# A change to a kernel

A Trainium2 kernel in Tile. Each change is traced through the code before it is run; then its result is given, and at the end why.

## The inputs

From the reference program:

~~~python
D_MODEL = 1024
BATCH = 1
SEQ = 2048
DEPTH = 1
DEC_BATCH = 8
DEC_SEQ = 4
PAST_LEN = 16384
PAGE_SIZE = 128
D_MIX = D_MODEL
GLA_HEADS = 4
GLA_DV = (D_MIX // 2) // GLA_HEADS
GLA_DK = GLA_DV // 2
GLA_KW = GLA_HEADS * GLA_DK
GLA_VW = GLA_HEADS * GLA_DV
GLA_GATE_RANK = 16
GLA_GATE_TAU = 16.0
SSD_INNER = D_MIX - GLA_VW
SSD_HEAD_DIM = 64
SSD_HEADS = SSD_INNER // SSD_HEAD_DIM
SSD_GROUPS = 2
SSD_STATE = 128
SSD_CONV = 4
SSD_CONV_CH = SSD_INNER + 2 * SSD_GROUPS * SSD_STATE
CHUNK = 64
MEM_LEN = 256
XA_HEADS = 4
XA_HEAD_DIM = D_MODEL // XA_HEADS
D_FF = -(-8 * D_MODEL // (3 * 256)) * 256
IN_SIZES = (GLA_KW, GLA_KW, GLA_VW, GLA_VW, GLA_GATE_RANK, SSD_INNER, SSD_CONV_CH, SSD_HEADS)
IN_COLS = sum(IN_SIZES)
EPS = 1e-6
kernel_name = 'hymba_gla_ssd_xmem_step'
~~~

The reference program's inputs, by name, type and shape:

~~~text
x_prompt: float32 [1, 2048, 1024]
x_sample: float32 [8, 4, 1024]
mem_prompt: float32 [1, 256, 1024]
state_gla: float32 [1, 8, 4, 64, 128]
state_ssm: float32 [1, 8, 8, 64, 128]
state_conv: float32 [1, 8, 3, 1024]
cache_mem_k: float32 [1, 8, 256, 4, 256]
cache_mem_v: float32 [1, 8, 256, 4, 256]
ln_mix_pre: float32 [1, 1024]
ln_mix_post: float32 [1, 1024]
w_in: float32 [1, 1024, 3096]
gla_gate_w2: float32 [1, 16, 256]
gla_gate_b: float32 [1, 256]
gla_norm_w: float32 [1, 128]
ssd_conv_w: float32 [1, 4, 1024]
ssd_conv_b: float32 [1, 1024]
ssd_dt_bias: float32 [1, 8]
ssd_A_log: float32 [1, 8]
ssd_D: float32 [1, 8]
ssd_norm_w: float32 [1, 512]
w_out: float32 [1, 1024, 1024]
ln_xa_pre: float32 [1, 1024]
ln_xa_post: float32 [1, 1024]
mem_norm_w: float32 [1, 1024]
w_xq: float32 [1, 1024, 1024]
w_xk: float32 [1, 1024, 1024]
w_xv: float32 [1, 1024, 1024]
w_xo: float32 [1, 1024, 1024]
ln_ffn_pre: float32 [1, 1024]
ln_ffn_post: float32 [1, 1024]
w_gate: float32 [1, 1024, 2816]
w_up: float32 [1, 1024, 2816]
w_down: float32 [1, 2816, 1024]
~~~

## The kernel

This version passes the check below. Parts that the changes do not touch are left out, as marked.

~~~python
from collections import deque
from contextlib import ExitStack
import numpy as np
import concourse.bass as bass
import concourse.tile as tile
from concourse import mybir
from concourse._compat import with_exitstack
from concourse.masks import make_identity
F32 = mybir.dt.float32
F32R = mybir.dt.float32r
I32 = mybir.dt.int32
# ... lines 12 to 17 stand in the diff
BT = 512
CH = 128
NS = 32
NR = 8
FF = 2816
FT = FF // P
EPS = 1e-6
MEM = 256
AHEAD = 40
COLS = dict(gmix=KT, gxa=KT, gff=KT, gmem=KT, gate_b=2, glaw=1, convw=32, convb=8, dtb=8, alog=8, Dh=8, D=4, ssd_w=4)
def f(ap):
    return ap.bitcast(F32)
@with_exitstack
def hymba_kernel(ctx: ExitStack, tc: tile.TileContext, a: dict, o: dict, dbg: dict | None = None):
# ... lines 32 to 36 left out
    const = ctx.enter_context(tc.tile_pool(name="const", bufs=1))
    sctx = ctx.enter_context(ExitStack())
    samp = sctx.enter_context(tc.tile_pool(name="samp", bufs=1, side="right"))
    small = ctx.enter_context(tc.tile_pool(name="small", bufs=4))
    wctx = ctx.enter_context(ExitStack())
    wp = wctx.enter_context(tc.tile_pool(name="wp", bufs=2))
# ... lines 43 to 45 left out
    def mxt():
        return mx.tile([P, 512], F32, name="mx")
    def acct():
        return acc.tile([P, 512], F32, name="acc")
    side, back = deque(), deque()
    def step(q):
        while q:
            try:
                next(q[0])
                return
            except StopIteration:
                q.popleft()
    def drain(q):
        while q:
            step(q)
    NJ = seq // 256
    mixT = tc.dram_tile([NJ, P, 2048], F32, name="mixT")
    def cload(name, shape, src, eng=None):
# ... lines 64 to 66 left out
    ident = const.tile([P, P], F32, name="ident")
# ... lines 68 to 81 left out
    gmix, gxa, gff, gmem, gate_b, glaw, convb, dtb, alog, Dh, Dw, ssdw = (
        cv[n] for n in ("gmix", "gxa", "gff", "gmem", "gate_b", "glaw", "convb", "dtb", "alog", "Dh", "D", "ssd_w"))
    convw = cv["convw"].rearrange("p (i j) -> p i j", j=4)
    last = [None]
    def wload(src, pieces=1, pool=None, raws=None):
        raw = (raws or wp).tile([P, 1024], F32, name="wraw", bufs=2)
        nc.sync.dma_start(out=raw, in_=src)
        hi, lo = ((pool or wp).tile([P, 1024], F32R, name=n, bufs=1 if pool else 3) for n in ("whi", "wlo"))
        w = 1024 // pieces
        with tc.high_priority(offset=AHEAD):
# ... lines 92 to 96 left out
    def three(ps, wh, wl, ah, al, start, stop, more=False):
        nc.tensor.matmul(ps, lhsT=wh, rhs=ah, start=start, stop=False, skip_group_check=more)
        nc.tensor.matmul(ps, lhsT=wh, rhs=al, start=False, stop=False, skip_group_check=more)
        nc.tensor.matmul(ps, lhsT=wl, rhs=ah, start=False, stop=stop, skip_group_check=more)
    def rstd_of(ss, n, width, rows=P, cols=1):
        ms = small.tile([P, 8], F32, name="ms")
        nc.vector.tensor_scalar(ms[:rows, :cols], ss, 1.0 / width, EPS, op0=ALU.mult, op1=ALU.add)
        rs = small.tile([P, 8], F32, name=n)
        nc.gpsimd.tensor_tensor(out=rs[:rows, :cols], in0=ms[:rows, :cols], in1=nhalf[:rows, :cols], op=ALU.pow)
        return rs
# ... lines 107 to 117 left out
        nc.scalar.activation(e, e, AF.Exp, scale=-1.0)
# ... lines 119 to 131 left out
        for j, ps in enumerate(pss):
            nc.scalar.activation(t[:, j], ps[:, 0:w], AF.Abs, bias=gate_b[:, j:j + 1])
            nc.vector.tensor_scalar(out[:, j], ps[:, 0:w], gate_b[:, j:j + 1], 0.0, op0=ALU.add, op1=ALU.min)
        nc.scalar.activation(t, t, AF.Exp, scale=-1.0)
        nc.scalar.activation(t, t, AF.Ln, bias=1.0)
# ... lines 137 to 145 left out
    pa1 = lctx.enter_context(tc.tile_pool(name="pa1", bufs=1, reuse_waits="tile"))
    actx = ExitStack()
    def right_pool(name):
        return actx.enter_context(tc.tile_pool(name=name, bufs=1, side="right", reuse_waits="tile"))
# ... lines 150 to 157 left out
    nxt = deque()
# ... lines 159 to 166 left out
            sss = small.tile([P, 8], F32, name="ss")
# ... lines 168 to 176 left out
        ss = small.tile([P, 8], F32, name="ss")
# ... lines 178 to 191 left out
        rs = rstd_of(ss[:, 0:4], "rs", D, cols=4)
        if has_s:
            nc.vector.tensor_copy(rcol[:, 0:4], rs[:, 0:4])
        ps = mxt()
# ... lines 196 to 211 left out
        sx = None
        if has_s:
            sx = pa1.tile([P, 8, NS], F32, name="sx")
# ... lines 215 to 223 left out
        for kt in range(KT):
# ... lines 225 to 244 left out
    for _ in tokens(0):
# ... lines 246 to 276 left out
    def memory():
      with ExitStack() as mctx:
        pm = mctx.enter_context(tc.tile_pool(name="pm", bufs=1, side="right"))
# ... lines 280 to 284 left out
        def load(q):
            r = mt_([P, 2, MEM], "memr", bufs=2)
            nc.scalar.dma_start(out=r, in_=a["memT"][q * 2 * P:(q + 1) * 2 * P].rearrange("(k p) m -> p k m", p=P))
            raws.append(r)
        def parts(q):
            r = raws[q]
            for k in range(2):
                kt = 2 * q + k
                nc.scalar.activation(mh[:, kt], r[:, k], AF.Copy, scale=gmem[:, kt:kt + 1])
                nc.vector.scalar_tensor_tensor(ml[:, kt], r[:, k], gmem[:, kt:kt + 1], f(mh)[:, kt], op0=ALU.mult, op1=ALU.subtract)
# ... lines 295 to 297 left out
        order = mctx.enter_context(ExitStack())
        order.enter_context(tc.issue_after(last[0].ins))
        ss = mt_([P, 2], "mss")
# ... lines 301 to 310 left out
        rs = rstd_of(ss[:, 0:2], "rs", D, cols=2)
        ps = mxt()
# ... lines 313 to 391 left out
    def block(b):
# ... lines 393 to 395 left out
        xh, xl, sx = xst.pop(b)
# ... lines 397 to 402 left out
        def pieces(pss):
            if has_s:
                return [(pss[0][:, 0:272], 0, 272, False), (pss[1][:, 0:240], 272, 512, False), (pss[1][:, 240:272], 0, 32, True)]
            return [(pss[0], 0, 512, False)]
# ... lines 407 to 454 left out
        for pp, lo, hi, of_s in fm_narrow(12):
# ... lines 456 to 462 left out
        drain(side)
# ... lines 464 to 499 left out
        bb = pa.tile([P, 4, BT], F32, name="bd")
# ... lines 501 to 561 left out
        drain(side)
# ... lines 563 to 565 left out
        if has_s:
            side.append(s_turn(s_z, psv, pa.tile([P, 512], F32, name="xdt")[:NS]))
            drain(back)
# ... lines 569 to 578 left out
        def turned(first, c, y):
            ps = mxt()
            for j in range(4):
                nc.tensor.transpose(ps[:, j * P:(j + 1) * P], y[:, j * P:(j + 1) * P], ident)
            if c % 2 == 0:
                mts[first] = pa2.tile([P, 2, 4, CH], F32, name="mt", bufs=2)
            m = mts[first][:, c % 2]
            if first:
                for j in range(4):
                    nc.scalar.activation(m[:, j], ps[:, j * P:(j + 1) * P], AF.Copy, scale=ssdw[:, j:j + 1])
            else:
                nc.scalar.activation(m, ps.rearrange("p (j t) -> p j t", t=CH), AF.Copy, scale=glaw)
            if c % 2 == 1:
                nc.scalar.dma_start(out=mixT[b * (NCH // 2) + c // 2].rearrange("p (h k t) -> p h k t", h=2, t=CH)[:, :, first:first + 4], in_=mts[first])
# ... lines 593 to 650 left out
            ss = small.tile([P, 8], F32, name="ss")
# ... lines 652 to 674 left out
        pg, psv = tm(1)
# ... lines 676 to 712 left out
        drain(side)
        if b + 1 < NB:
            drain(nxt)
# ... lines 716 to 755 left out
            ss = small.tile([P, 8], F32, name="ss")
# ... lines 757 to 770 left out
    drain(back)
# ... lines 772 to 781 left out
    hX = tc.dram_tile([seq, D], F32, name="hX")
    hXs = tc.dram_tile([NS, D], F32, name="hXs")
    sm2 = {}
    def sample_mixer():
      mixS, rsel, rmk = (sm2[n] for n in ("mixS", "rsel", "rmk"))
      with ExitStack() as mctx:
        pm = mctx.enter_context(tc.tile_pool(name="sm", bufs=1, side="right", reuse_waits="tile"))
# ... lines 789 to 1002 left out
            ss = small.tile([P, 8], F32, name="ss")
# ... lines 1004 to 1031 left out
    def residual(parts, ss, rows, xs, of=None):
        st = small.tile([P, 8], F32, name="st", bufs=2)
        nc.vector.tensor_tensor(st[:rows, 0:1], ss[:rows, 0:1], ss[:rows, 1:2], op=ALU.add)
        rs = rstd_of(st[:rows, 0:1], "rs", D, rows=rows)
        for m, x, s in zip(parts, xs, of or parts):
            nc.vector.scalar_tensor_tensor(m[:rows], s[:rows], rs[:rows, 0:1], x[:rows], op0=ALU.mult, op1=ALU.add)
# ... lines 1038 to 1041 left out
    half = lambda t: [t[:, 0:512], t[:, 512:1024]]
# ... lines 1043 to 1062 left out
        ps = mxt()
        for kt in range(KT):
# ... lines 1065 to 1073 left out
    def samples():
        nonlocal ps_
        yield from sample_mixer()
        with tc.tile_pool(name="ps", bufs=1, side="right", reuse_waits="tile") as ps_:
            for st in (s_mix, s_query, s_attend, s_out):
                yield from st()
    def s_mix():
        m = ps_.tile([NS, D], F32, name="s_h")
        ss = small.tile([P, 8], F32, name="s_sq", bufs=1)
# ... lines 1083 to 1087 left out
        ss = small.tile([P, 8], F32, name="ss")
        nc.scalar.activation(hn, m, AF.Square, accum_out=ss[:NS, 0:1])
        rs = rstd_of(ss[:NS, 0:1], "rs", D, rows=NS)
# ... lines 1091 to 1101 left out
    def s_attend():
        q = sv["qT"]
        psc = mxt()
        for r in range(NR):
            qm = ps_.tile([P, KT, NS], F32, name="sqm", bufs=1)
            nc.vector.tensor_tensor(qm, q, sm2["rmk"][:, r].rearrange("p s t -> p (s t)").unsqueeze(1).broadcast_to([P, KT, NS]), op=ALU.mult)
            for kt in range(KT):
                hd = kt // 2
# ... lines 1110 to 1116 left out
        nm = small.tile([P, 8], F32, name="nm")
        sm = small.tile([P, 8], F32, name="sm")
# ... lines 1119 to 1124 left out
        ps = mxt()
        for mt in range(2):
            nc.tensor.transpose(ps[:, mt * P:(mt + 1) * P], p[:, mt * P:(mt + 1) * P], ident)
        pT = ps_.tile([P, 8, NS], F32, name="spT", bufs=1)
# ... lines 1129 to 1144 left out
        ps = mxt()
# ... lines 1146 to 1153 left out
        ss = small.tile([P, 8], F32, name="s_sq", bufs=1)
# ... lines 1155 to 1162 left out
    accA = ctx.enter_context(tc.tile_pool(name="accA", bufs=2, space=PSUM))
    accB = ctx.enter_context(tc.tile_pool(name="accB", bufs=1, space=PSUM))
    accC = ctx.enter_context(tc.tile_pool(name="accC", bufs=1, space=PSUM))
    pf, praw, pst = (ctx.enter_context(tc.tile_pool(name=n, bufs=1, reuse_waits="tile")) for n in ("pf", "praw", "pst"))
    rctx, xctx = (ctx.enter_context(ExitStack()) for _ in range(2))
# ... lines 1168 to 1174 stand in the diff
        for g in list(posts):
            try:
                next(g)
            except StopIteration:
                posts.remove(g)
    NU = FT // 2
    xp = tc.dram_tile([7, NJ, P, 512], F32, name="xp")
    xps = tc.dram_tile([7, P, 2 * NS], F32, name="xps")
    xq = tc.dram_tile([NJ, P, 2048], F32, name="xq")
    pT = tc.dram_tile([NJ, P, 2048], F32, name="pT")
    aT = tc.dram_tile([NJ, P, NU, 512], F32, name="aT")
    wT = tc.dram_tile([4, P, NU, 512], F32, name="wT")
    yp = tc.dram_tile([NJ, P, 2048], F32, name="yp")
    BLOCKS = [list(range(j, min(j + 3, NJ))) for j in range(0, NJ, 3)]
    PARTS = [(0, 2), (2, 3), (5, 3), (8, 3)]
    AT = {"C11": 0, "C12": 1, "C21": 2, "C22": 3}
# ... lines 1191 to 1196 stand in the diff
        nc.vector.tensor_tensor(b(t, 1), b(b2, 1), b(t, 0), op=ALU.subtract)
        yield
        nc.vector.tensor_tensor(b(b2, 0), b(b2, 1), b(b2, 0), op=ALU.subtract)
        nc.vector.tensor_tensor(b(b1, 1), b(b1, 1), b(t, 1), op=ALU.subtract)
    def pieces(w, b1, b2, t, dst):
        def put(i, t, at):
            nc.gpsimd.dma_start(out=dst(i), in_=t[:, at * w:(at + 1) * w])
        put(0, b1, 0)
        put(1, b1, 1)
        put(5, b2, 1)
        for _ in sums(w, b1, b2, t):
            put(3, t, 0)
            put(2, t, 1)
            yield
        put(4, b2, 0)
        put(6, b1, 1)
    def sample_chunk():
# ... lines 1214 to 1232 stand in the diff
    def weight_sums(src, dst, u):
        b1, b2, t = (stage() for _ in range(3))
        for n, b in enumerate((b1, b2)):
            nc.sync.dma_start(out=b, in_=src(n))
        yield
        yield
        for _ in sums(512, b1, b2, t):
            nc.gpsimd.dma_start(out=dst[0][:, u], in_=t[:, 0:512])
            nc.gpsimd.dma_start(out=dst[1][:, u], in_=t[:, 512:1024])
            yield
# ... lines 1243 to 1329 stand in the diff
        srcs = [wd(0, 0), wd(0, 1), ts(1), ts(0), ts(2), wd(1, 1), ts(3)]
        def part(i, k0, k1):
# ... lines 1332 to 1341 stand in the diff
        ws = NS // 2 if blk == len(BLOCKS) - 1 else 0
        w = n * P + ws
        by = lambda r: r[:, 0:4 * w].rearrange("p (k w) -> p k w", w=w)
        def part(i, n0, n1):
# ... lines 1346 to 1412 stand in the diff
    def rows(j, m):
        return slice((2 * j + m) * P, (2 * j + m + 1) * P)
    def add_rows(t, src):
        nc.gpsimd.dma_start(out=t, in_=src, accum_op=ALU.add)
    def rstd_rows(ss):
        st = small.tile([P, 8], F32, name="sq3", bufs=4)
        nc.vector.tensor_tensor(st[:, 0:1], ss[:, 0:1], ss[:, 1:2], op=ALU.add)
        return rstd_of(st[:, 0:1], "rs", D)
    def scaled(y, rs, ga):
        nc.vector.scalar_tensor_tensor(y, y, rs[:, 0:1], ga, op0=ALU.mult, op1=ALU.mult)
    def pause(n):
# ... lines 1424 to 1434 stand in the diff
            if name in KEEP or name == "C21":
                nc.scalar.copy(t, ps)
            else:
                nc.vector.tensor_tensor(t, ps, t, op=ALU.add)
# ... lines 1439 to 1513 stand in the diff
            if i not in sg:
                sg[i] = pg.tile([P, 384], F32, name="sg", bufs=5)
            t = sg[i][:, 0:w]
            if name in KEEP:
                nc.scalar.copy(t, ps[:, 0:w])
            elif name == "C21":
# ... lines 1520 to 1526 stand in the diff
        js = BLOCKS[blk]
        n = len(js)
        og = pg.tile([P, 1536], F32, name="og")[:, 0:n * 512].rearrange("p (j q c) -> p j q c", q=4, c=P)
        by = lambda x: x[:, 0:n * P].rearrange("p (j c) -> p j c", c=P)
        def ev(name, ps):
            if name in KEEP:
                t = t3[KEEP[name]] = pg.tile([P, 384], F32, name="t", bufs=3)
                nc.scalar.copy(t[:, 0:w], ps[:, 0:w])
                return
            i = AT[name]
            s = sg[i]
            t = ps
            if name != "C21":
                t = t3[name]
                nc.vector.tensor_tensor(t[:, 0:w], ps[:, 0:w], t[:, 0:w], op=ALU.add)
            nc.vector.tensor_tensor(og[:, :, i], by(t), by(s), op=ALU.mult)
            if w > n * P:
                nc.vector.tensor_tensor(s_f[:, 2 * u + i // 2, i % 2], t[:, n * P:w], s[:, n * P:w], op=ALU.mult)
# ... lines 1545 to 1594 stand in the diff
        ss = small.tile([P, 8], F32, name="s_sq", bufs=1)
        ws = deque()
        def load(i):
            if i < 2 * FT:
                n, kt = divmod(i, FT)
                w = pd.tile([P, 512], F32, name="w", bufs=3)
                nc.sync.dma_start(out=w, in_=a["w_down"][n, kt // 2, :, (kt % 2) * 512:(kt % 2 + 1) * 512])
                ws.append(w)
# ... lines 1603 to 1605 left out
        for n in range(2):
            ps = mxt()
            for kt in range(FT):
                load(n * FT + kt + 2)
                g0 = (kt % 4) * 32
                nc.tensor.matmul(ps[g0:g0 + 32], lhsT=s_f[:, kt].rearrange("p h t -> p (h t)"), rhs=ws.popleft(),
                                 start=kt < 4, stop=kt >= FT - 4, tile_position=(0, g0))
# ... lines 1613 to 1632 stand in the diff
            return res_g(i)
# ... lines 1634 to 1647 stand in the diff
        rate[:] = RATES[kind]
        if kind == "o":
            gain_row(px, "ln_mix_post")
            for u in range(4):
                aux.append(weight_sums(lambda n, u=u: flat2(wqk)[n, u], wX[1], u))
        if kind == "s":
            for u in range(4):
                aux.append(weight_sums(lambda n, u=u: flat2(wvo)[n, u], wX[2], u))
        if kind == "v":
            gain_row(px, "ln_xa_post")
        if kind == "g":
            if i == 0:
                pg = fctx.enter_context(tc.tile_pool(name="pg", bufs=1, reuse_waits="tile"))
            for u in range(NU):
# ... lines 1662 to 1673 stand in the diff
        samp2 = ctx.enter_context(tc.tile_pool(name="samp2", bufs=1, side="right", reuse_waits="tile"))
        sm2["mixS"] = samp2.tile([P, 8, NS], F32, name="mixS")
        sm2["rsel"] = samp2.tile([NS, NR], F32, name="rsel")
        sm2["rmk"] = samp2.tile([P, NR, NR, 4], F32, name="rmk")
        s_f = samp2.tile([P, FT, 2, NS // 2], F32, name="s_f")
# ... lines 1679 to 1758 stand in the diff
def _tm(w):
    k, n = w.shape
    return np.ascontiguousarray(w.reshape(k // 256, 2, P, n // 512, 512).transpose(3, 0, 2, 1, 4)).reshape(n // 512, k // 256, P, 1024)
def _quads(w):
# ... lines 1763 to 1810 left out
def kernel(**inputs):
# ... lines 1812 to 1826 left out
    got = r.results[0]
    return tuple(np.ascontiguousarray(t) for t in unlay({n: got[f"out_{n}_dram"] for n in outs}, seq))
~~~

## The check

Each version is built for the chip and then run in the instruction-level simulator with its race detector on. The run must end, and the outputs must be finite and agree with the reference within bounds. A version can fail by a data race, a semaphore race, a deadlock, NaN or inf, wrong values, a read of memory that it has not written, or a refusal by the build. The simulator fills memory that was never written with NaN and refuses most reads of bytes that still belong to an earlier tile. Tile gives a tile its slot at its first write; tiles of one tag take their slots in the order in which the code first writes them, while other ready work may be reordered; a deadlock over slots is found when the kernel is built. The race detector takes semaphore waits and drains, with what follows from them, as order. Queue order serves between TensorE's matmuls and transposes, except in the row-tile case below; on another engine it does not order a compute instruction's write after an earlier compute instruction's read, whatever the distance. It also counts as data races, when nothing orders them, two engines on one PSUM bank and 32-partition quadrant, reads included; two matmuls from different row tiles of one tiling mode into one bank and quadrant; and two Pool instructions in which different Q7 cores both read or both write the same 16 partitions, the cores being counted from each operand's start partition. A wait on an engine's compute instruction covers its earlier compute instructions. Most reads of SBUF or PSUM bytes last written under another tensor's name are refused, padding included.

## Change 1, to the kernel above

~~~diff
--- before.py
+++ after.py
@@ -12,6 +12,7 @@
 AF = mybir.ActivationFunctionType
 ALU = mybir.AluOpType
 PSUM = bass.MemoryType.PSUM
+ENGINES = {getattr(mybir.EngineType, n) for n in ("PE", "DVE", "Activation", "Pool", "SP")}
 P = 128
 D = 1024
 KT = D // P
@@ -1168,7 +1169,6 @@
     rp = rctx.enter_context(tc.tile_pool(name="rx", bufs=1, reuse_waits="tile"))
     px = xctx.enter_context(tc.tile_pool(name="px", bufs=1, side="right", reuse_waits="tile"))
     RW = 2048
-    YB = 6
     pg = pd = samp2 = s_f = None
     posts = []
     def tick():
@@ -1191,6 +1191,21 @@
     KEEP = {"p0": "C11", "p2": "C12", "p3": "C22"}
     def stage():
         return pst.tile([P, 1024], F32, name="st", bufs=3)
+    chain, seen = {}, [None]
+    def pin(loose=False):
+        traced = nc.cur_bb.bb.instructions
+        k = len(traced)
+        new = []
+        while k and traced[k - 1] is not seen[0]:
+            k -= 1
+            new.append(traced[k])
+        for i in reversed(new):
+            if loose or i.engine not in ENGINES or not i.name.startswith("I-"):
+                continue
+            if i.engine in chain:
+                tc.add_manual_dep(i, chain[i.engine], mybir.DependencyInfo(mybir.DependencyClass.NoSync, mybir.DependencyReason.DATA), reason="order of issue")
+            chain[i.engine] = i.name
+        seen[0] = traced[len(traced) - 1]
     def sums(w, b1, b2, t):
         b = lambda t, i: t[:, i * w:(i + 1) * w]
         nc.vector.tensor_tensor(b(t, 0), b(b2, 0), b(b1, 0), op=ALU.subtract)
@@ -1214,19 +1229,25 @@
         cw = NS // 2
         w = 4 * cw
         t = [stage() for _ in range(3)]
+        hs = []
         for half in range(2):
-            h = pg.tile([P, D], F32, name="h")
+            h = pg.tile([P, D], F32, name="h", bufs=1)
             nc.sync.dma_start(out=h[:cw], in_=hXs[half * cw:(half + 1) * cw])
+            yield
+            yield
             ss = small.tile([P, 8], F32, name="ss")
             for n in range(2):
                 junk = mxt()
                 nc.scalar.activation(junk[:cw], h[:cw, n * 512:(n + 1) * 512], AF.Square, accum_out=ss[:cw, n:n + 1])
             nc.vector.tensor_tensor(ss[:cw, 2:3], ss[:cw, 0:1], ss[:cw, 1:2], op=ALU.add)
             rs = rstd_of(ss[:cw, 2:3], "rs", D, rows=cw)
+            yield
             nc.vector.tensor_scalar(h[:cw], h[:cw], rs[:cw, 0:1], None, op0=ALU.mult)
+            yield
             ps = mxt()
             for kt in range(KT):
                 nc.tensor.transpose(ps[:, kt * cw:(kt + 1) * cw], h[:cw, kt * P:(kt + 1) * P], ident[:cw, :cw])
+            yield
             nc.vector.tensor_tensor(t[half][:, 0:2 * w].rearrange("p (k t) -> p k t", t=cw), ps[:, 0:2 * w].rearrange("p (k t) -> p k t", t=cw),
                                     gff.unsqueeze(2).broadcast_to([P, KT, cw]), op=ALU.mult)
         yield from pieces(w, *t, lambda i: xps[i])
@@ -1243,87 +1264,91 @@
         nc.gpsimd.dma_start(out=dst[2][:, u], in_=b2[:, 0:512])
         nc.gpsimd.dma_start(out=dst[3][:, u], in_=b1[:, 512:1024])
         yield
-    def unit(got, src, n):
-        w = n * P
-        raw = praw.tile([P, 2048], F32, name="raw", bufs=2)
-        q = src(raw)
-        t = {}
-        def op(out, x, y, o):
-            t[out] = pf.tile([P, 512], F32, name="sum", bufs=2)[:, 0:w].rearrange("p (k c) -> p k c", c=P)
+    TURN = [0, 1, 3, 2, 5, 4, 6]
+    class Unit:
+        def __init__(self, src, n):
+            self.w = n * P
+            self.q = src(praw.tile([P, 2048], F32, name="raw", bufs=2))
+            self.t, self.got = {}, {}
+        def op(self, out, x, y, o):
+            t, q = self.t, self.q
+            t[out] = pf.tile([P, 512], F32, name="sum", bufs=2)[:, 0:self.w].rearrange("p (k c) -> p k c", c=P)
             x, y = (q[i] if isinstance(i, int) else t[i] for i in (x, y))
             nc.vector.tensor_tensor(t[out], x, y, op=o)
-        def parts(v):
+        def hi(self, i):
+            if i == 1:
+                self.op("S1", 2, 3, ALU.add)
+            if i == 3:
+                self.op("S2", "S1", 0, ALU.subtract)
+            if i == 2:
+                self.op("S4", 1, "S2", ALU.subtract)
+            if i == 5:
+                self.op("S3", 0, 2, ALU.subtract)
+            v = {0: self.q[0], 1: self.q[1], 6: self.q[3]}
+            v = v[i] if i in v else self.t[{3: "S1", 2: "S2", 5: "S4", 4: "S3"}[i]]
+            w = self.w
             s = pf.tile([P, 1024], F32R, name="s", bufs=4)
             hi, lo = s[:, 0:w], s[:, 512:512 + w]
             h3, l3 = (x.rearrange("p (k c) -> p k c", c=P) for x in (hi, lo))
             nc.scalar.activation(h3, v, AF.Copy)
-            nc.vector.tensor_tensor(l3, v, f(h3), op=ALU.subtract)
-            got.append((hi, lo))
-        yield
-        op("S1", 2, 3, ALU.add)
-        parts(q[0])
-        yield
-        op("S2", "S1", 0, ALU.subtract)
-        parts(q[1])
-        yield
-        parts(t["S2"])
-        yield
-        parts(t["S1"])
-        op("S4", 1, "S2", ALU.subtract)
-        yield
-        op("S3", 0, 2, ALU.subtract)
-        parts(t["S3"])
-        yield
-        parts(t["S4"])
-        yield
-        parts(q[3])
-        yield
-    def unit_x(got, src, j):
+            self.got[i] = hi, lo
+            return lambda: nc.vector.tensor_tensor(l3, v, f(h3), op=ALU.subtract)
+    def unit_x(src, j):
         def load(raw):
             nc.sync.dma_start(out=raw, in_=src[j])
             v = raw.rearrange("p (h u e t) -> p h u e t", h=2, e=2, t=P)
             return [v[:, i // 2, :, i % 2] for i in range(4)]
-        return unit(got, load, 4)
-    def unit_g(got, u, m):
+        return Unit(load, 4)
+    def unit_g(u, m):
         def load(raw):
             nc.sync.dma_start(out=raw, in_=a["w_gu"][m, u].rearrange("p q c -> p (q c)"))
             return [raw[:, i * 512:(i + 1) * 512].rearrange("p (k c) -> p k c", c=P) for i in range(4)]
-        return unit(got, load, 4)
-    def unit_d(got, p, j):
+        return Unit(load, 4)
+    def unit_d(p, j):
         u0, n = PARTS[p]
         def load(raw):
             r = raw[:, 0:n * 512]
             nc.sync.dma_start(out=r, in_=aT[j][:, u0:u0 + n].rearrange("p u c -> p (u c)"))
             v = r.rearrange("p (u e h t) -> p u e h t", e=2, h=2, t=P)
             return [v[:, :, i % 2, i // 2] for i in range(4)]
-        return unit(got, load, n)
-    res = [None] * 7
-    made = [0]
-    ring = [7, None]
-    def room():
-        k = made[0] % ring[0]
-        made[0] += 1
-        return (ring[1] if k == 7 else rp).tile([P, 2 * RW], F32R, name=f"r{k}")
-    def residents(loads):
-        flat = [(i, ld) for i in range(7) for ld in loads[i]]
-        q = deque()
-        def ld(k):
-            if k < len(flat):
-                q.append(flat[k][1](stage()))
-        for k in range(3):
-            ld(k)
-        yield
-        for k, (i, _) in enumerate(flat):
-            if k == 0 or flat[k - 1][0] != i:
-                r = room()
-                hi, lo = r[:, 0:RW], r[:, RW:2 * RW]
-            for v, at in q.popleft():
-                nc.scalar.activation(at(hi), v, AF.Copy)
-                nc.vector.tensor_tensor(at(lo), v, f(at(hi)), op=ALU.subtract)
-            ld(k + 3)
-            if k + 1 == len(flat) or flat[k + 1][0] != i:
-                res[i] = hi, lo
-                yield
+        return Unit(load, n)
+    made, ring = [0], [7, None]
+    inside, spent = {}, set()
+    class Pieces:
+        def __init__(self, k, loads):
+            self.k, self.at, self.full = k, {}, set()
+            self.flat = [(i, n + 1 == len(loads[i]), ld) for i in TURN for n, ld in enumerate(loads[i])]
+            self.n, self.lo, self.q = 0, None, deque()
+        def load(self):
+            n = self.n + len(self.q)
+            if n < len(self.flat):
+                self.q.append(self.flat[n][2](stage()))
+        def smaller(self):
+            if self.lo:
+                self.lo()
+                self.lo = None
+                i, end, _ = self.flat[self.n - 1]
+                if end:
+                    self.full.add(i)
+                self.load()
+        def step(self):
+            self.smaller()
+            if self.n == len(self.flat):
+                return
+            i, _, _ = self.flat[self.n]
+            if i not in self.at:
+                k = made[0] % ring[0]
+                if k in inside and inside[k] not in spent:
+                    return
+                made[0] += 1
+                inside[k] = self.k, i
+                r = (ring[1] if k == 7 else rp).tile([P, 2 * RW], F32R, name=f"r{k}")
+                self.at[i] = r[:, 0:RW], r[:, RW:2 * RW]
+            v, at = self.q.popleft()
+            hi, l = (at(r) for r in self.at[i])
+            nc.scalar.activation(hi, v, AF.Copy)
+            self.lo = lambda: nc.vector.tensor_tensor(l, v, f(hi), op=ALU.subtract)
+            self.n += 1
     def res_w(w, t, u0, n):
         wd = lambda h, e: w[h, u0:u0 + n, :, e * 512:(e + 1) * 512].rearrange("u p c -> p u c")
         ts = lambda i: t[i][:, u0:u0 + n]
@@ -1332,10 +1357,10 @@
             def load(t):
                 v = t[:, 0:(k1 - k0) * 512]
                 nc.sync.dma_start(out=v.rearrange("p (k c) -> p k c", c=512), in_=srcs[i][:, k0:k1])
-                return [(v, lambda r: r[:, k0 * 512:k1 * 512])]
+                return v, lambda r: r[:, k0 * 512:k1 * 512]
             return load
         cuts = [(0, 2), (2, n)] if n > 2 else [(0, n)]
-        return residents([[part(i, *c) for c in cuts] for i in range(7)]), 512
+        return [[part(i, *c) for c in cuts] for i in range(7)], 512
     def res_g(blk):
         js = BLOCKS[blk]
         n = len(js)
@@ -1346,67 +1371,18 @@
             def load(t):
                 v = t[:, 0:(n1 - n0) * 512]
                 nc.sync.dma_start(out=v.rearrange("p (j c) -> p j c", c=512), in_=xp[i, js[n0]:js[n0] + n1 - n0].rearrange("j p c -> p j c"))
-                return [(v.rearrange("p (j k c) -> p k j c", k=4, c=P), lambda r: by(r)[:, :, n0 * P:n1 * P].rearrange("p k (j c) -> p k j c", c=P))]
+                return v.rearrange("p (j k c) -> p k j c", k=4, c=P), lambda r: by(r)[:, :, n0 * P:n1 * P].rearrange("p k (j c) -> p k j c", c=P)
             return load
         def sample_part(i):
             def load(t):
                 v = t[:, 0:4 * ws]
                 nc.sync.dma_start(out=v, in_=xps[i])
-                return [(v.rearrange("p (k c) -> p k c", c=ws), lambda r: by(r)[:, :, n * P:w])]
+                return v.rearrange("p (k c) -> p k c", c=ws), lambda r: by(r)[:, :, n * P:w]
             return load
         cuts = [(0, 2), (2, n)] if n > 2 else [(0, n)]
-        return residents([[part(i, *c) for c in cuts] + ([sample_part(i)] if ws else []) for i in range(7)]), w
-    tail = [None]
-    rate, due = [0, 0], [0, 0]
-    aux = deque()
-    def group(got, n, w, ev, nxt_):
-        def product(ps, i, start, rs):
-            (sh, sl), (rh, rl) = got[i], rs[i]
-            for k in range(n):
-                ks, c = slice(k * P, (k + 1) * P), slice(k * w, (k + 1) * w)
-                three(ps[:, 0:w], sh[:, ks], sl[:, ks], rh[:, c], rl[:, c], start and k == 0, k == n - 1, not start)
-        def after():
-            for q in nxt_:
-                step(q)
-            tick()
-            for i, q in enumerate((back, aux)):
-                due[i] += rate[i]
-                while due[i] >= 10:
-                    due[i] -= 10
-                    step(q)
-        A = accA.tile([P, 512], F32, name="accA")
-        product(A, 0, True, res)
-        ev("p0", A)
-        after()
-        if tail[0]:
-            tail[0]()
-        B = accB.tile([P, 512], F32, name="accB")
-        product(B, 1, True, res)
-        ev("C11", B)
-        after()
-        product(A, 2, False, res)
-        ev("p2", A)
-        after()
-        C = accC.tile([P, 512], F32, name="accC")
-        product(C, 3, True, res)
-        ev("p3", C)
-        after()
-        product(A, 4, False, res)
-        ev("C22", A)
-        after()
-        product(C, 5, False, res)
-        ev("C12", C)
-        after()
-        mine = list(res)
-        def last(between=None):
-            product(A, 6, False, mine)
-            if between:
-                between()
-            ev("C21", A)
-            after()
-            tail[0] = None
-        tail[0] = last
+        return [[part(i, *c) for c in cuts] + ([sample_part(i)] if ws else []) for i in range(7)], w
     gain = {}
+    later = []
     def gain_row(pool, src):
         gain[src] = pool.tile([P, D], F32, name="ga")
         nc.sync.dma_start(out=gain[src], in_=a[src].broadcast_to([P, D]))
@@ -1424,11 +1400,11 @@
         for _ in range(n):
             yield
     def quads(j, post, squares):
-        y, ss = {}, {}
+        y, ss, both = {}, {}, {}
         def ev(name, ps):
             m, n = divmod(AT[KEEP.get(name, name)], 2)
             if m not in y:
-                y[m] = px.tile([P, D], F32, name="y", bufs=YB)
+                y[m] = px.tile([P, D], F32, name="y", bufs=4)
                 if squares:
                     ss[m] = small.tile([P, 8], F32, name="sq2", bufs=8)
             t = half(y[m])[n]
@@ -1439,75 +1415,78 @@
             if name in KEEP:
                 return
             if squares:
-                nc.scalar.activation(mxt() if name == "C22" else ps, t, AF.Square, accum_out=ss[m][:, n:n + 1])
+                later.append(lambda: nc.scalar.activation(mxt(), t, AF.Square, accum_out=ss[m][:, n:n + 1]))
             if name in ("C12", "C21"):
-                posts.append(post(j, m, y, ss))
+                posts.append(post(j, m, y[m], ss.get(m), both))
         return ev
-    def turned_to(src, dst, by=None):
+    def turned(u, by=None):
+        ps = [mxt(), mxt()]
+        for kt in range(KT):
+            nc.tensor.transpose(ps[kt // 4][:, kt % 4 * P:(kt % 4 + 1) * P], u[:, kt * P:(kt + 1) * P], ident)
         for n in range(2):
-            ps = mxt()
-            for kk in range(4):
-                kt = 4 * n + kk
-                nc.tensor.transpose(ps[:, kk * P:(kk + 1) * P], src[:, kt * P:(kt + 1) * P], ident)
-            d = half(dst)[n]
+            d = half(u)[n]
             if by is None:
-                nc.scalar.copy(d, ps)
+                nc.scalar.copy(d, ps[n])
             elif n == 0:
                 for kk in range(4):
-                    nc.scalar.activation(d[:, kk * P:(kk + 1) * P], ps[:, kk * P:(kk + 1) * P], AF.Copy, scale=by[:, kk:kk + 1])
+                    nc.scalar.activation(d[:, kk * P:(kk + 1) * P], ps[n][:, kk * P:(kk + 1) * P], AF.Copy, scale=by[:, kk:kk + 1])
             else:
-                nc.vector.tensor_tensor(d.rearrange("p (k t) -> p k t", t=P), ps.rearrange("p (k t) -> p k t", t=P),
+                nc.vector.tensor_tensor(d.rearrange("p (k t) -> p k t", t=P), ps[n].rearrange("p (k t) -> p k t", t=P),
                                         by[:, 4:8].unsqueeze(2).broadcast_to([P, 4, P]), op=ALU.mult)
     def after_rows(j, m, y, ss, ga, x):
+        yield
+        yield
         rs = rstd_rows(ss)
         yield
         scaled(y, rs, gain[ga])
         add_rows(y, x[rows(j, m)])
         yield from pause(4)
         nc.gpsimd.dma_start(out=hX[rows(j, m)], in_=y)
-        u = px.tile([P, D], F32, name="u", bufs=2)
+        u = px.tile([P, D], F32, name="u", bufs=4)
         s2 = small.tile([P, 8], F32, name="ss")
         nc.scalar.activation(u, y, AF.Square, accum_out=s2[:, 0:1])
+        yield
         rs = rstd_of(s2[:, 0:1], "rs", D)
         yield
         nc.scalar.activation(u, y, AF.Copy, scale=rs[:, 0:1])
         yield
-        yield
         return u
-    def after_mix(j, m, y, ss):
-        u = yield from after_rows(j, m, y[m], ss[m], "ln_mix_post", a["x"])
-        turned_to(u, y[m])
-        yield
-        nc.gpsimd.dma_start(out=xq[j][:, m * D:(m + 1) * D], in_=y[m])
-    def after_scores(j, m, y, _):
-        y = y[m]
+    def after_mix(j, m, y, ss, _):
+        u = yield from after_rows(j, m, y, ss, "ln_mix_post", a["x"])
+        turned(u)
+        yield
+        nc.gpsimd.dma_start(out=xq[j][:, m * D:(m + 1) * D], in_=u)
+    def after_scores(j, m, y, *_):
         yv = y.rearrange("p (h m) -> p h m", m=MEM)
         sm = small.tile([P, 8], F32, name="sm")
         nm = small.tile([P, 8], F32, name="nm")
+        yield
         nc.vector.tensor_reduce(nm[:, 0:4], yv, axis=mybir.AxisListType.X, op=ALU.max, negate=True)
-        yield
-        for hd in range(4):
-            nc.scalar.activation(yv[:, hd], yv[:, hd], AF.Exp, bias=nm[:, hd:hd + 1], accum_out=sm[:, hd:hd + 1])
+        for h0 in (0, 2):
+            yield
+            for hd in (h0, h0 + 1):
+                nc.scalar.activation(yv[:, hd], yv[:, hd], AF.Exp, bias=nm[:, hd:hd + 1], accum_out=sm[:, hd:hd + 1])
         yield
         nc.vector.reciprocal(sm[:, 0:4], sm[:, 0:4])
-        u = px.tile([P, D], F32, name="u", bufs=2)
-        for hd in range(4):
+        u = px.tile([P, D], F32, name="u", bufs=4)
+        for hd in (1, 3, 0, 2):
             t = u[:, hd * MEM:(hd + 1) * MEM]
             if hd % 2:
+                nc.vector.tensor_scalar(t, yv[:, hd], sm[:, hd:hd + 1], None, op0=ALU.mult)
+            else:
                 nc.scalar.activation(t, yv[:, hd], AF.Copy, scale=sm[:, hd:hd + 1])
-            else:
-                nc.vector.tensor_scalar(t, yv[:, hd], sm[:, hd:hd + 1], None, op0=ALU.mult)
-        yield
-        yield
-        turned_to(u, y)
-        yield
-        nc.gpsimd.dma_start(out=pT[j][:, m * D:(m + 1) * D], in_=y)
-    def after_values(j, m, y, ss):
-        u = yield from after_rows(j, m, y[m], ss[m], "ln_xa_post", hX)
-        turned_to(u, y[m], gff)
+        yield
+        yield
+        turned(u)
+        yield
+        nc.gpsimd.dma_start(out=pT[j][:, m * D:(m + 1) * D], in_=u)
+    def after_values(j, m, y, ss, both):
+        u = yield from after_rows(j, m, y, ss, "ln_xa_post", hX)
+        turned(u, gff)
+        both[m] = u
         if m:
             yield
-            yield from pieces(512, y[0], y[1], px.tile([P, D], F32, name="u", bufs=2), lambda i: xp[i, j])
+            yield from pieces(512, both[0], u, stage(), lambda i: xp[i, j])
     def evac_gate(sg, w):
         def ev(name, ps):
             i = AT[KEEP.get(name, name)]
@@ -1520,7 +1499,7 @@
                 nc.scalar.activation(t, ps[:, 0:w], AF.Silu)
             else:
                 nc.vector.tensor_tensor(t, ps[:, 0:w], t, op=ALU.add)
-                nc.scalar.activation(t, t, AF.Silu)
+                later.append(lambda: nc.scalar.activation(t, t, AF.Silu))
         return ev
     def evac_up(sg, w, blk, u):
         t3 = {}
@@ -1545,50 +1524,48 @@
             if name == "C21":
                 nc.gpsimd.dma_start(out=aT[js[0]:js[0] + n, :, u].rearrange("j p c -> p j c"), in_=og.rearrange("p j q c -> p j (q c)"))
         return ev
-    def after_last(j, m, y):
+    def after_down(j, m, y):
         add_rows(y, yp[j][:, m * D:(m + 1) * D])
-        yield from pause(5)
+        yield from pause(6)
         ss = small.tile([P, 8], F32, name="sq2", bufs=8)
         for n in range(2):
             nc.scalar.activation(mxt(), half(y)[n], AF.Square, accum_out=ss[:, n:n + 1])
+        yield
         rs = rstd_rows(ss)
         yield
         scaled(y, rs, gain["ln_ffn_post"])
         add_rows(y, hX[rows(j, m)])
         yield from pause(5)
         nc.gpsimd.dma_start(out=o["y"][rows(j, m)], in_=y)
-    def evac_d(p, j):
-        y = pd.tile([P, 2048], F32, name="y", bufs=4)
+    def evac_d(p, j, z, h):
+        y = {}
         final = p == len(PARTS) - 1
-        last = final and j == NJ - 1
-        if last:
-            ss = [small.tile([P, 8], F32, name="sq2", bufs=8) for _ in range(2)]
-            hs = pd.tile([P, 2048], F32, name="y", bufs=4)
-            nc.sync.dma_start(out=y, in_=yp[j])
-            nc.sync.dma_start(out=hs.rearrange("p (m c) -> p m c", m=2), in_=hX[2 * j * P:(2 * j + 2) * P].rearrange("(m p) c -> p m c", p=P))
+        ss = [small.tile([P, 8], F32, name="sq2", bufs=8) for _ in range(2)] if z else None
         def ev(name, ps):
-            i = AT[KEEP.get(name, name)]
-            t = y[:, i * 512:(i + 1) * 512]
-            if not last and (name in KEEP or name == "C21"):
-                nc.scalar.copy(t, ps)
+            m, n = divmod(AT[KEEP.get(name, name)], 2)
+            if m not in y:
+                y[m] = pd.tile([P, D], F32, name="y", bufs=7)
+            t = half(y[m])[n]
+            if name in KEEP or name == "C21":
+                if z:
+                    nc.vector.tensor_tensor(t, ps, half(z[m])[n], op=ALU.add)
+                else:
+                    nc.scalar.copy(t, ps)
             else:
                 nc.vector.tensor_tensor(t, ps, t, op=ALU.add)
             if name in KEEP:
                 return
-            if last:
-                m, n = divmod(i, 2)
+            if z:
                 nc.scalar.activation(mxt() if name == "C22" else ps, t, AF.Square, accum_out=ss[m][:, n:n + 1])
                 nc.vector.tensor_tensor(t, t, half(gain["ln_ffn_post"])[n], op=ALU.mult)
-                if name in ("C12", "C21"):
-                    r = y[:, m * D:(m + 1) * D]
-                    residual([r], ss[m], P, [hs[:, m * D:(m + 1) * D]])
-                    nc.sync.dma_start(out=o["y"][rows(j, m)], in_=r)
-            elif final:
-                if name in ("C12", "C21"):
-                    m = i // 2
-                    posts.append(after_last(j, m, y[:, m * D:(m + 1) * D]))
-            elif name == "C21":
-                nc.gpsimd.dma_start(out=yp[j], in_=y, **(dict(accum_op=ALU.add) if p else {}))
+            if name in ("C12", "C21"):
+                if z:
+                    residual([y[m]], ss[m], P, [h[m]])
+                    nc.sync.dma_start(out=o["y"][rows(j, m)], in_=y[m])
+                elif final:
+                    posts.append(after_down(j, m, y[m]))
+                else:
+                    nc.gpsimd.dma_start(out=yp[j][:, m * D:(m + 1) * D], in_=y[m], **(dict(accum_op=ALU.add) if p else {}))
         return ev
     def samples_down():
         m = pd.tile([P, D], F32, name="m")[:NS]
@@ -1613,20 +1590,29 @@
                 yield
             t = m[:, n * 512:(n + 1) * 512]
             fold(t, ps)
+            yield
             nc.scalar.activation(ps[:NS], t, AF.Square, accum_out=ss[:NS, n:n + 1])
+            yield
             nc.vector.tensor_tensor(t, t, half(gain["ln_ffn_post"])[n][:NS], op=ALU.mult)
             yield
-        h = pd.tile([P, 2048], F32, name="y", bufs=4)[:NS, 0:D]
+        h = pd.tile([P, D], F32, name="y", bufs=7)[:NS]
         nc.sync.dma_start(out=h, in_=hXs)
         yield
+        yield
         residual([m], ss, NS, [h])
+        yield
         nc.sync.dma_start(out=o["ys"], in_=m[:NS])
         yield
     passes = [(kind, 0, list(range(NJ))) for kind in "osv"]
     passes += [("g", b, [(u, m) for u in range(NU) for m in range(2)]) for b in range(len(BLOCKS))]
     passes += [("d", p, list(range(NJ))) for p in range(len(PARTS))]
-    RATES = {"o": (0, 4), "s": (0, 4), "v": (0, 0), "g": (4, 4), "d": (0, 2)}
+    RATES = {"o": (0, 4), "s": (0, 4), "v": (0, 0), "g": (4, 4), "d": (0, 4)}
+    rate, due = [0, 0], [0, 0]
+    aux = deque()
     flat2 = lambda w: w.rearrange("n u p k c -> n u p (k c)")
+    work = [(k, g, len(gs) - n) for k, (_, _, gs) in enumerate(passes) for n, g in enumerate(gs)]
+    begins = [n == 0 or work[n - 1][0] != k for n, (k, _, _) in enumerate(work)]
+    XG, GD = 3, 3 + len(BLOCKS)
     def stays(k):
         kind, i, _ = passes[k]
         if kind == "g":
@@ -1634,14 +1620,12 @@
         if kind == "d":
             return res_w(a["w_down"], wT, *PARTS[i])
         return res_w(*{"o": (a["w_out"], wX[0]), "s": (flat2(wqk), wX[1]), "v": (flat2(wvo), wX[2])}[kind], 0, 4)
-    def unit_of(k, g):
-        got = []
-        kind, i, _ = passes[k]
-        if kind == "g":
-            return got, deque([unit_g(got, *g)])
-        if kind == "d":
-            return got, deque([unit_d(got, i, g)])
-        return got, deque([unit_x(got, {"o": mixT, "s": xq, "v": pT}[kind], g)])
+    units = {}
+    def load_unit(n):
+        if n < len(work):
+            k, g, _ = work[n]
+            kind, i, _ = passes[k]
+            units[n] = unit_g(*g) if kind == "g" else unit_d(i, g) if kind == "d" else unit_x({"o": mixT, "s": xq, "v": pT}[kind], g)
     def enter(k):
         nonlocal pg, pd
         kind, i, _ = passes[k]
@@ -1662,12 +1646,12 @@
                 if u % (len(BLOCKS) - 1) == i:
                     aux.append(weight_sums(lambda n, u=u: a["w_down"][n, u], wT, u))
         if kind == "d" and i == 0:
-            tail[0]()
             fctx.close()
             pd = ctx.enter_context(tc.tile_pool(name="pd", bufs=1, reuse_waits="tile"))
             gain_row(pd, "ln_ffn_post")
             aux.append(samples_down())
             ring[:] = 8, pd
+            made[0] = 7
     def leave_attention():
         nonlocal samp2, s_f
         xctx.close()
@@ -1679,80 +1663,133 @@
         back.append(samples())
     def before_loads(k):
         kind, i, _ = passes[k]
-        drain(aux)
+        if kind != "d":
+            drain(aux)
         if kind == "g" and i + 2 == len(BLOCKS):
+            pin()
             drain(back)
+            pin(True)
             drain(deque([sample_chunk()]))
-    fctx = ctx.enter_context(ExitStack())
-    work = [(k, g, len(gs) - n) for k, (_, _, gs) in enumerate(passes) for n, g in enumerate(gs)]
-    XG = 3
-    loads, width = stays(0)
-    ready = deque([loads])
-    got, first = unit_of(*work[0][:2])
-    while first or ready:
-        step(ready)
-        step(first)
-    nxt = unit_of(*work[1][:2])
-    step(nxt[1])
     def change_rooms():
         nonlocal rp, RW
         rctx.close()
         RW = 1536
         made[0] = 0
+        inside.clear()
         rp = ctx.enter_context(tc.tile_pool(name="rf", bufs=1, reuse_waits="tile"))
+    order = []
+    for n, (k, _, _) in enumerate(work):
+        first = [(n, 0)]
+        if n:
+            first.insert(0 if begins[n] and k in (XG, GD) else 1, (n - 1, 6))
+        order += first + [(n, i) for i in TURN[1:6]]
+    order.append((len(work) - 1, 6))
+    NAMES = {0: "p0", 1: "C11", 2: "p2", 3: "p3", 4: "C22", 5: "C12", 6: "C21"}
+    fctx = ctx.enter_context(ExitStack())
+    seen[0] = nc.cur_bb.bb.instructions[len(nc.cur_bb.bb.instructions) - 1]
+    ahead_ = 4
+    lo = [None]
+    def part(e):
+        if lo[0]:
+            lo[0]()
+            lo[0] = None
+        if e < len(order):
+            n, i = order[e]
+            lo[0] = units[n].hi(i)
+            if i == 6:
+                load_unit(n + 2)
+    def pieces_of(k):
+        loads, width[k] = stays(k)
+        p = Pieces(k, loads)
         for _ in range(3):
-            step(ready)
-    evs = {}
-    for n, (k, g, left) in enumerate(work):
-        kind, i, gs = passes[k]
-        if k == XG and left == len(gs):
-            tail[0](change_rooms)
-            while ready:
-                step(ready)
-        if left == len(gs):
-            enter(k)
-        w = width
-        after_ = unit_of(*work[n + 2][:2]) if n + 2 < len(work) else None
-        todo = [nxt[1]] if nxt else []
-        if left == 2 and kind != "d":
-            before_loads(k)
-        if k + 1 < len(passes):
-            if left == 2:
-                loads, width_ = stays(k + 1)
-                ready = deque([loads])
-                step(ready)
-            if left == 1:
-                width = width_
-                if k + 1 != XG:
-                    todo.append(ready)
-        if kind == "g":
-            u, m = g
-            if m == 0:
-                sg = {}
-                ev = evac_gate(sg, w)
+            p.load()
+        return p
+    width = {}
+    now, coming = pieces_of(0), None
+    load_unit(0)
+    load_unit(1)
+    for e in range(ahead_):
+        now.step()
+        now.step()
+        part(e)
+    evs, banks, held = {}, {}, {}
+    z = h = None
+    for e, (n, i) in enumerate(order):
+        k, g, left = work[n]
+        kind, b, gs = passes[k]
+        if i == 0:
+            cur = n
+            if begins[n]:
+                if coming:
+                    now, coming = coming, None
+                enter(k)
+            held[n] = now
+            w = width[k]
+            if kind == "g":
+                if g[1] == 0:
+                    sg = {}
+                evs[n] = evac_gate(sg, w) if g[1] == 0 else evac_up(sg, w, b, g[0])
+            elif kind == "d":
+                if n + 1 == len(work):
+                    z, h = [stage(), stage()], [stage(), pd.tile([P, D], F32, name="m")]
+                    for m in range(2):
+                        nc.sync.dma_start(out=z[m], in_=yp[g][:, m * D:(m + 1) * D])
+                        nc.sync.dma_start(out=h[m], in_=hX[rows(g, m)])
+                evs[n] = evac_d(b, g, z, h)
             else:
-                ev = evac_up(sg, w, i, u)
-            group(got, 4, w, ev, todo)
-        elif kind == "d":
-            ev = evs.pop(n) if n in evs else evac_d(i, g)
-            if n + 1 < len(work):
-                evs[n + 1] = evac_d(passes[work[n + 1][0]][1], work[n + 1][1])
-            group(got, PARTS[i][1], 512, ev, todo)
-        else:
-            ev = quads(g, *{"o": (after_mix, "ln_mix_post"), "s": (after_scores, None), "v": (after_values, "ln_xa_post")}[kind])
-            group(got, 4, 512, ev, todo)
+                evs[n] = quads(g, *{"o": (after_mix, True), "s": (after_scores, False), "v": (after_values, True)}[kind])
+            if left == 2 and k + 1 < len(passes):
+                before_loads(k)
+                coming = pieces_of(k + 1)
+        nt = PARTS[b][1] if kind == "d" else 4
+        w = width[k]
+        if i == 0:
+            banks[n, "A"] = accA.tile([P, 512], F32, name="accA")
+        if i == 1:
+            banks[n, "B"] = accB.tile([P, 512], F32, name="accB")
+        if i == 3:
+            banks[n, "C"] = accC.tile([P, 512], F32, name="accC")
+        ps = banks[n, {1: "B", 3: "C", 5: "C"}.get(i, "A")]
+        while i not in held[n].full:
+            held[n].step()
+        (sh, sl), (rh, rl) = units[n].got[i], held[n].at[i]
+        start = i in (0, 1, 3)
+        for kt in range(nt):
+            ks, c = slice(kt * P, (kt + 1) * P), slice(kt * w, (kt + 1) * w)
+            three(ps[:, 0:w], sh[:, ks], sl[:, ks], rh[:, c], rl[:, c], start and kt == 0, kt == nt - 1, not start)
+        if i == 6 and n + 1 < len(work) and begins[n + 1] and k + 1 == XG:
+            change_rooms()
+            for _ in range(4):
+                coming.step()
+        if left == 1:
+            spent.add((k, i))
+        evs[n](NAMES[i], ps)
+        todo, later[:] = list(later), []
+        for fn in todo:
+            fn()
+        part(e + ahead_)
+        p = coming if work[cur][2] == 1 and work[cur][0] + 1 != XG else now if begins[cur] else None
+        if p:
+            p.step()
+            if k == XG and begins[cur]:
+                p.step()
+        tick()
+        due[1] += rate[1]
+        while due[1] >= 10:
+            due[1] -= 10
+            step(aux)
+        pin()
+        due[0] += rate[0]
+        while due[0] >= 10:
+            due[0] -= 10
+            step(back)
+        pin(True)
         if samp2 is None and k == XG and not posts:
             leave_attention()
-        if nxt:
-            drain(nxt[1])
-            got = nxt[0]
-        if after_:
-            step(after_[1])
-        nxt = after_
-    tail[0]()
     while posts:
         tick()
     drain(aux)
+    pin()
 def _fm(w):
     k, n = w.shape
     return np.ascontiguousarray(w.reshape(k // P, P, n // P, P).transpose(2, 1, 0, 3)).reshape(n // P, P, k)
~~~

### Trace

1. Hunks in order.
- `ENGINES` is added and `YB` goes.
- `pin` chains traced instructions per engine with NoSync edges.
- `sample_chunk` gets yields and `h` gets bufs=1.
- `Unit` replaces `unit`: tags "raw" (2), "sum" (2), "s" (4).
- `Pieces` replaces `residents`: tag "st" (3), rooms `r0`..`r7`, with `inside` and `spent`.
- `group` and `tail` go.
- `quads`: "y" has bufs 4, "u" bufs 4, and squares go through `later`. `turned` holds two "mx" banks.
- `evac_d`: "y" is [P, 1024] with bufs 7.
- `RATES["d"]` becomes (0, 4).
- The main loop walks `order`, with products in `TURN` order.

2. Product order against the accumulators. A takes 0, 2, 4, 6; B takes 1; C takes 3, 5. `start = i in (0, 1, 3)`. With TURN 0, 1, 3, 2, 5, 4, 6, p3 = C(3), p2 = A(0+2), C12 = C(3+5)+p2 and C22 = A(0+2+4)+p3. These are the removed code's sums, only in another order. `(n,0)` precedes `(n-1,6)`, so two A banks are live, and accA has bufs=2. The values hold.

3. `later`: does a lambda see a changed `t`? `t`, `m` and `n` are locals of each `ev` call, and `todo, later[:] = list(later), []` copies before clearing. The Square of C12 is traced before `tick()` starts its post. Sound.

4. "raw" slots: `load_unit(n + 2)` is traced right after `hi(6)`, one step before the smaller half that reads raw(n). The new DMA on SP waits for that DVE read. Between the two, the pinned DVE work waits for no load queued on SP later. With `ahead_ = 4`, that load comes four positions before `(n,6)`, while `drain(aux)` comes at `(n,0)`, so the two do not meet. No cycle here.

5. Positions. NJ = 2048/256 = 8. Unit 0 has six entries (e=0..5), and every later unit has seven, so `(n,0)` stands at 7n−1 and `(n,6)` at 7n+7. Thus (7,0)=48, (8,0)=55, (9,0)=62 and (8,6)=63.

6. The "st" tag has 3 slots. It is used by `Pieces.load` and by `weight_sums` (`b1, b2, t = (stage() for _ in range(3))`). b1 and b2 are first written by DMA at the first aux step; `t` is first written by DVE in `sums` at the third, after two yields. Question: can a piece still hold the third slot when `t` is written, with its last reader pinned behind that write?

7. First pass "o". Eight `now.step()` calls run before the loop, each from the second on tracing the previous smaller half and one load. e=0: 9 highs, 11 loads; e=2: 11 highs, 13 loads. The aux rate of 4 gives `due[1]` = 4, 8, 12, so b1 and b2 are written at e=2. L14 is loaded at e=3 and hi14 traced at e=5. The aux steps after that are e=4 and e=7. At e=7 the entry is (0,6), whose `while i not in held[n].full: held[n].step()` traces lo14 before the aux step writes `t`. This pass closes, with the order inside one iteration deciding it.

8. Pass "s", loading. At e=41 (left 2) `drain(aux)` empties the queue and `pieces_of(1)` loads L1..L3. `coming.step()` runs at e=48..54 (left 1), and `now.step()` at e=55..61 (`begins[8]`).
- The rooms never make it return early. Room 0 needs (0,0), spent at e=48; room 1 (0,1), spent at 50, used at 50; room 2 (0,3), 51, used at 52; room 3 (0,2), 52, used at 54; room 4 (0,5), 53, used at 56; room 5 (0,4), 54, used at 58; room 6 (0,6), 56, used at 60.
- The `while` makes no extra step either: product 0 is full at e=50, 1 at 52, 3 at 54, 2 at 56, 5 at 58 and 4 at 60, each before its use at 55, 57, 58, 59, 60, 61.

So at step e, hi number e−47 is traced, lo number e−48, and load number e−45 up to 14. L14 is loaded at e=59, and hi14 is traced at e=61 with lo14 left in `self.lo`.

9. Pass "s", aux. The rate is 4 in both passes, so after step e the running total is 4(e+1), and an aux step falls where it crosses a multiple of 10. e=54 gives 220 exactly. Next: 232 at e=57 (b1, b2), 240 at e=59 (second yield), 252 at e=62 (`sums`, first write of `t`). `enter(1)` appended the four generators at e=55, so the first of them takes these steps.

10. Slots by first write: ..., L10, L11, L12 (e=57), b1, b2 (e=57), L13 (e=58), L14 (e=59), t (e=62). b1 takes L10's slot after lo10 (e=58), b2 takes L11's after lo11 (e=59), and L13 takes L12's after lo12 (e=60). b1 and b2 stay held, since `sums` reads them together with `t`. L14 therefore takes L13's slot after lo13 (e=61). `t` can only take L14's slot, which is free after lo14.

11. When is lo14 traced? At e=62 the entry is (9,0). Product 0 is full, `coming` is None, `begins[9]` is False and left is 7, so `p` is None and no step is made. lo14 comes at e=63, in the `while` of (8,6). The aux step of e=62 is traced earlier, with `pin()` right after it.

12. Does the order bind? `pin` calls `tc.add_manual_dep(i, chain[i.engine], ...)` for each DVE instruction. The subtract that first writes `t` (e=62) and lo14 (e=63) are both `nc.vector`, so lo14 must follow that write. The write needs L14's slot, whose release needs lo14. That is a cycle, and no unpinned engine choice breaks it. The scheduler cannot move lo14 forward past the edge.

13. Other places, briefly. `residual` at the end reads `h[m]`, loaded from hX into a stage or "m" tile. The sample path's `h` with bufs=1 is consumed by transposes before the next half loads. PSUM slots of "mx" rest on left-out lines. None of these comes before the cycle at e=62.

14. Weighing: the cycle follows from fixed counts and does not depend on timing. It would be met while the kernel is being built, before any value or race is examined. What remains uncertain is how `pin`'s edges read inside the builder. The forecast is a deadlock over the "st" slots in the second pass.

Verdict before the run: it deadlocks (chance of passing: 10 in 100).

### Result

The version deadlocked.

~~~text
DeadlockException: Deadlock detected!
Tile y_8664 (needed by I-8666, InstTensorCopy from kernel.py::1412) is waiting for a slot of tag 'y' (without tag= or offset=, a tile's tag is its name) of pool 'px' (bufs=4); all of that tag's slots are held by y_8344, y_8393, y_8489, y_8562.
Tile raw_8783 (needed by I-8784, InstDMACopy from kernel.py::1298) is waiting for a slot of tag 'raw' (without tag= or offset=, a tile's tag is its name) of pool 'praw' (bufs=2); all of that tag's slots are held by raw_8425, raw_8594.
If the tiles on a line above must be live at the same time, raise bufs= for their tag or give some of them another tag.
  line 1861, in kernel: with tile.TileContext(nc) as tc:
~~~

## Trying a fix

The message names `y_8664`, held out by four older `y` tiles; the wait of `raw_8783` likely follows. Unit n first writes its two `y` tiles at 7n−1 and 7n+2. C12 starts the first post at 7n+4, and `pause(4)` puts the Activation copy into `u` at its tick 9, position 7n+13. Position 7n+13 also holds unit n+2's p0 copy, traced earlier on the same pinned engine: a cycle from `bufs=4`. Shortening the pause releases both tiles one position earlier without more space. The same slip in `st`: steps 10 to 12 hold, and in pass "v" `pieces` writes `stage()` at 7n+18 (158 for unit 20), while L1..L3, loaded at 153, are read only from 167. Aux must wait for the pieces, and `pieces` must take `u`.

~~~diff
--- before.py
+++ after.py
@@ -1441,5 +1441,5 @@
         scaled(y, rs, gain[ga])
         add_rows(y, x[rows(j, m)])
-        yield from pause(4)
+        yield from pause(3)
         nc.gpsimd.dma_start(out=hX[rows(j, m)], in_=y)
         u = px.tile([P, D], F32, name="u", bufs=4)
@@ -1487,5 +1487,5 @@
         if m:
             yield
-            yield from pieces(512, both[0], u, stage(), lambda i: xp[i, j])
+            yield from pieces(512, both[0], u, px.tile([P, D], F32, name="u", bufs=4), lambda i: xp[i, j])
     def evac_gate(sg, w):
         def ev(name, ps):
@@ -1776,5 +1776,5 @@
         tick()
         due[1] += rate[1]
-        while due[1] >= 10:
+        while due[1] >= 10 and 6 in now.full:
             due[1] -= 10
             step(aux)
~~~

The `y` copies into `u` move to 7n+12 and 7n+15, ahead of the writes at 7n+13 and 7n+16. At 7n+17 pass "v" holds two `u` tiles, the scratch tile and the next `u`: exactly four. Aux steps wait until the last piece is split, so no `st` write precedes a needed release; the saved `due` runs later, in a short burst. No pool grows. The risks are left-out `mx` and sample lines, and a fault hidden behind the deadlock. Chance of passing: 66 in 100.

The patched version passed the check.

The run confirms that the three edits together build and pass; they were not run on a chip, and neither "st" edit was run alone. The patch cures the fault for the check. It gives up one pause position and aux work beside piece splitting. "Aux must wait" and "`pieces` must take `u`" are too strong: `def stage()` reads `bufs=3`, and a separate tag for the scratch tiles would also break those cycles, given space.

## Why change 1 failed

The rule that decides is in `pin`: its `add_manual_dep` edges keep each engine in traced order, so on one engine a slot's last read must be traced before the write that reuses the slot, even inside one iteration, where `evs[n](NAMES[i], ps)` comes before `tick()`. The old kernel had `YB = 6` and no such edges. For "st" the same rule applies to the Vector engine; there the old post took its scratch tile from tag "u", not from `stage()`.

On a chip. The build stops while the instructions are being ordered, so no program exists and nothing reaches a chip.

The trace in hindsight. The forecast of a deadlock was right, but its cause was not the reported one. Step 14's "a deadlock over the "st" slots in the second pass" is false as the reported fault: the "y" cycle closes in the first pass at e=13, before e=62. Step 1 noted "y" with bufs 4, but no step counted its tiles. Step 7's "This pass closes" holds for "st" alone, and step 13's "None of these comes before the cycle at e=62" left the posts' tiles out.

Step 5's formula does not hold everywhere: `(0,0)` stands at 0, at the first unit of the first "g" pass and of the first "d" pass `(n-1,6)` comes before `(n,0)`, and the last unit's product 6 stands one place earlier. Apart from `(0,0)`, it is right in the first two passes, where the counts used it.

The "st" counts in steps 7 to 11 recount correctly, including `t` at e=62 ahead of lo14 at e=63. Step 6's list of the tag's users is short: it leaves out the `stage()` calls in `after_values`, in `sample_chunk` and for the last unit's `z` and `h`. The call in `after_values` makes the second "st" cycle. Neither of these "st" cycles was run separately; the patched version removes both. The message settles step 14's doubt about `pin`'s edges: they bind. Step 13's "mx" remark rested on left-out lines.

To carry over. When a change pins each engine to traced order, count for every tag the first writes that need a reused slot, above all where it also cuts the tag's bufs or gives the tag a new user. Check that the old tile's last read on that engine is traced earlier, also within one loop iteration, and that a last read on another engine does not itself wait for that write.
